# A change to a kernel

A Trainium2 kernel in Tile for eight cores. Each change is traced through the code before it is run; then its result is given, and at the end why.

## The inputs

From the reference program:

~~~python
D_MODEL = 2048
BATCH = 1
SEQ = 512
DEPTH = 1
RG_WIDTH = D_MODEL // 2
RG_BLOCKS = 16
RG_BLOCK_DIM = RG_WIDTH // RG_BLOCKS
RG_CONV = 4
RG_C = 8.0
ATTN_HEADS = 8
ATTN_HEAD_DIM = 64
ATTN_V_DIM = 2 * ATTN_HEAD_DIM
ATTN_QK_WIDTH = ATTN_HEADS * 2 * ATTN_HEAD_DIM
ATTN_WIDTH = ATTN_HEADS * ATTN_V_DIM
MIX_WIDTH = RG_WIDTH + ATTN_WIDTH
IN_WIDTH = 2 * RG_WIDTH + 2 * ATTN_QK_WIDTH + ATTN_WIDTH
IN_SPLITS = (RG_WIDTH, 2 * RG_WIDTH, 2 * RG_WIDTH + ATTN_QK_WIDTH, 2 * RG_WIDTH + 2 * ATTN_QK_WIDTH)
D_FF = 5632
FFN_CONV = 3
Q_BLOCK = 128
DEEPNORM_ALPHA = (2.0 * DEPTH) ** 0.25
DEEPNORM_BETA = (8.0 * DEPTH) ** -0.25
LN_EPS = 1e-5
RMS_EPS = 1e-5
kernel_name = "hymba_rglru_diffattn_alibi_convffn_deepnorm"
_drawn_inputs = setup_float32
def setup_float32(seed: int = 0) -> dict:
    key = jax.random.key(0)
    ks = jax.random.split(key, 24)
    f32 = jnp.float32
    nrm = lambda k, shape, s: jax.random.normal(k, shape, f32) * s
    a0 = jax.random.uniform(ks[9], (DEPTH, RG_WIDTH), f32, minval=0.9, maxval=0.999)
    return {
        "x": jax.random.normal(ks[0], (BATCH, SEQ, D_MODEL), f32),
        "w_in": nrm(ks[1], (DEPTH, D_MODEL, IN_WIDTH), D_MODEL ** -0.5),
        "rg_conv_w": nrm(ks[2], (DEPTH, RG_CONV, RG_WIDTH), RG_CONV ** -0.5),
        "rg_conv_b": nrm(ks[3], (DEPTH, RG_WIDTH), 0.01),
        "rg_gate_a_w": nrm(ks[4], (DEPTH, RG_BLOCKS, RG_BLOCK_DIM, RG_BLOCK_DIM), RG_BLOCK_DIM ** -0.5),
        "rg_gate_a_b": nrm(ks[5], (DEPTH, RG_WIDTH), 0.01),
        "rg_gate_x_w": nrm(ks[6], (DEPTH, RG_BLOCKS, RG_BLOCK_DIM, RG_BLOCK_DIM), RG_BLOCK_DIM ** -0.5),
        "rg_gate_x_b": nrm(ks[7], (DEPTH, RG_WIDTH), 0.01),
        "rg_lambda": jnp.log(a0) - jnp.log1p(-a0),
        "lam_q1": nrm(ks[10], (DEPTH, ATTN_HEAD_DIM), 0.1),
        "lam_k1": nrm(ks[11], (DEPTH, ATTN_HEAD_DIM), 0.1),
        "lam_q2": nrm(ks[12], (DEPTH, ATTN_HEAD_DIM), 0.1),
        "lam_k2": nrm(ks[13], (DEPTH, ATTN_HEAD_DIM), 0.1),
        "subln_g": 1.0 + nrm(ks[14], (DEPTH, ATTN_V_DIM), 0.02),
        "w_out": nrm(ks[15], (DEPTH, MIX_WIDTH, D_MODEL), MIX_WIDTH ** -0.5 * DEEPNORM_BETA),
        "ln_mix_g": 1.0 + nrm(ks[16], (DEPTH, D_MODEL), 0.02),
        "ln_mix_b": nrm(ks[17], (DEPTH, D_MODEL), 0.02),
        "w_up": nrm(ks[18], (DEPTH, D_MODEL, 2 * D_FF), D_MODEL ** -0.5),
        "ffn_conv_w": nrm(ks[19], (DEPTH, FFN_CONV, 2 * D_FF), FFN_CONV ** -0.5),
        "ffn_conv_b": nrm(ks[20], (DEPTH, 2 * D_FF), 0.01),
        "w_down": nrm(ks[21], (DEPTH, D_FF, D_MODEL), D_FF ** -0.5 * DEEPNORM_BETA),
        "ln_ffn_g": 1.0 + nrm(ks[22], (DEPTH, D_MODEL), 0.02),
        "ln_ffn_b": nrm(ks[23], (DEPTH, D_MODEL), 0.02),
    }
def setup_float32(seed=0):
    import zlib
    import numpy as np
    out = dict(_drawn_inputs(seed))
    spreads = {}
    factors = {'rg_conv_b': 23.838,
     'rg_gate_a_b': 200.0,
     'rg_gate_x_b': 187.259,
     'lam_q1': 8.0,
     'subln_g': 8.0,
     'ln_mix_g': 2.768,
     'ln_mix_b': 2.697,
     'ffn_conv_b': 8.0,
     'ln_ffn_g': 22.619,
     'ln_ffn_b': 23.016,
     'rg_gate_a_w': 3.454}
    for name, (base, spread) in spreads.items():
        noise = np.random.default_rng([zlib.crc32(name.encode()), seed]).standard_normal(out[name].shape)
        drawn = base * np.exp(spread * noise) if base else spread * noise
        out[name] = __import__('jax').numpy.asarray(drawn.astype(out[name].dtype))
    for name, factor in factors.items():
        out[name] = (out[name] * factor).astype(out[name].dtype)
    return out
def setup_inputs():
    return {k: jnp.asarray(v).astype(jnp.bfloat16) for k, v in setup_float32(0).items()}
~~~

## The kernel

This version passes the check below. Parts that the changes do not touch are left out, as marked.

~~~python
import math
from contextlib import ExitStack
import concourse.bass as bass
from concourse import mybir
ALL = [list(range(8))]
BF = mybir.dt.bfloat16
F32 = mybir.dt.float32
A = mybir.AluOpType
AF = mybir.ActivationFunctionType
AX = mybir.AxisListType
P = 128
S = 512
D = 2048
KT = D // P
RGW = 1024
DFF = 5632
FC = DFF // 8
ALPHA = 2.0 ** 0.25
LAM_INIT = 0.8 - 0.6 * math.exp(0.0)
# ... lines 20 to 30 stand in the diff
        tc.sbuf_pool(name="acts", bufs=1) as ap,
        tc.sbuf_pool(name="work", bufs=2) as wk,
        tc.psum_pool(name="psum", bufs=1) as pp,
    ):
        keep = ExitStack()
        keepall = ExitStack()
# ... lines 37 to 42 stand in the diff
        wiv = ins["w_in"][0, :, :].rearrange("(t p) f -> p t f", p=P)
        wo = wp.tile([P, 2, D], BF, name="wo")
        wu = wp.tile([P, KT, 2, FC], BF, name="wu")
        wuv = ins["w_up"][0, :, :].rearrange("(t p) (c f) -> p t c f", p=P, c=2)
        wdv = ins["w_down"][0, :, :]
        RX, RG, Q, K, V = range(5)
        flight = []
        def behind(dma, depth=3):
            if len(flight) >= depth:
                tc.add_manual_dep(dma.ins, flight[-depth].ins.name,
                                  mybir.DependencyInfo(mybir.DependencyClass.Sync, mybir.DependencyReason.DATA))
            flight.append(dma)
        def load_wi(b):
            behind(sy.dma_start(out=wi[b][:], in_=wiv[:, :, bass.ds(pid * P + b * RGW, P)]))
        for t in range(2):
            behind(sy.dma_start(out=xrow[t][:], in_=xv[:, t, :]))
        load_wi(K)
        for t in range(2, 4):
            behind(sy.dma_start(out=xrow[t][:], in_=xv[:, t, :]))
        load_wi(Q)
        load_wi(RX)
        load_wi(RG)
        load_wi(V)
        xres = ap.tile([P, 4, 256], BF, name="xres")
        for t in range(4):
            sy.dma_start(
# ... lines 69 to 71 left out
        for j in range(2):
            behind(sy.dma_start(out=wo[:, j, :], in_=ins["w_out"][0, bass.ds(pid * P + j * RGW, P), :]))
        FH = FC // 2
        for fh in range(2):
            for c in range(2):
                for dq in range(4):
                    behind(sy.dma_start(
                        out=wu[:, 4 * dq:4 * dq + 4, c, FH * fh:FH * fh + FH],
# ... lines 80 to 83 left out
        gp.memset(idf[:], 1.0)
        gp.affine_select(out=idf[:], in_=idf[:], compare_op=A.is_equal, fill=0.0, base=0,
                         pattern=[[-1, P]], channel_multiplier=1)
        gp.tensor_copy(idb[:], idf[:])
        vrow = cp.tile([9, P], BF, name="vrow")
        frow = cp.tile([4, 11 * P], BF, name="frow")
        gb8 = cp.tile([8, 4, 256], BF, name="gb8")
# ... lines 91 to 95 left out
        gp.dma_start(out=vrow[0:4, :], in_=ins["rg_conv_w"][0, :, mine])
        for i, nm in enumerate(["rg_conv_b", "rg_gate_a_b", "rg_gate_x_b", "rg_lambda"]):
            gp.dma_start(out=vrow[4 + i:5 + i, :], in_=ins[nm][0:1, mine])
        gp.dma_start(out=vrow[8:9, :], in_=ins["subln_g"][0:1, :])
        for i, nm in enumerate(["rg_gate_a_w", "rg_gate_x_w"]):
            gp.dma_start(out=wst[:, i, :],
                         in_=ins[nm][0, bass.ds(pid * 2, 2), :, :].rearrange("a i j -> (a i) j"))
        mneg = cp.tile([P, P], BF, name="mneg")
        gp.memset(mneg[:], 0.0)
        gp.affine_select(out=mneg[:], in_=mneg[:], compare_op=A.is_ge, fill=-1e30, base=0,
                         pattern=[[-1, P]], channel_multiplier=1)
        bones = cp.tile([P, P], F32, name="bones")
        gp.memset(bones[:], 1.0 / D)
        b3 = bones[:].rearrange("p (a b) -> p a b", b=8)
        gp.affine_select(out=b3, in_=b3, compare_op=A.is_ge, fill=0.0, base=0,
                         pattern=[[-8, 16], [0, 8]], channel_multiplier=1)
        gp.affine_select(out=b3, in_=b3, compare_op=A.is_ge, fill=0.0, base=7,
# ... lines 113 to 116 left out
        gp.memset(kp[:], 0.0)
        for r in (0, 64):
            gp.iota(kp[r:r + 1, :], pattern=[[P, 4], [0, P]], base=0, channel_multiplier=0,
                    allow_small_or_imprecise_dtypes=True)
            gp.iota(kp[r + 32:r + 33, :], pattern=[[0, 4], [1, P]], base=0, channel_multiplier=0,
                    allow_small_or_imprecise_dtypes=True)
        gp.memset(on64[:], 1.0)
# ... lines 124 to 129 left out
        for i, nm in enumerate(["lam_q1", "lam_k1", "lam_q2", "lam_k2"]):
            gp.dma_start(out=lqk[:, i, :], in_=ins[nm][0:1, :].to_broadcast([P, 64]))
        cw = ins["ffn_conv_w"][0, :, :].rearrange("k (c f) -> k c f", c=2)
        cb = ins["ffn_conv_b"][0:1, :].rearrange("k (c f) -> k c f", c=2)
        for r, n, src in ((0, 3, cw), (3, 1, cb)):
            gp.dma_start(out=frow[r:r + n, 0:1280].rearrange("k (c f) -> k c f", c=2),
                         in_=src[:, :, bass.ds(pid * FC, 640)])
            gp.dma_start(out=frow[r:r + n, 1280:1408].rearrange("k (c f) -> k c f", c=2),
                         in_=src[:, :, bass.ds(pid * FC + 640, 64)])
        for i, nm in enumerate(["ln_mix_g", "ln_mix_b", "ln_ffn_g", "ln_ffn_b"]):
            gp.dma_start(out=gb8[:, i, :], in_=ins[nm][0, :].rearrange("(g c) -> g c", g=8))
        ve.memset(wab[:], 0.0)
        ve.memset(wxb[:], 0.0)
        for i, w in enumerate((wab, wxb)):
            for j in range(2):
                ve.tensor_copy(w[64 * j:64 * j + 64, 64 * j:64 * j + 64], wst[64 * j:64 * j + 64, i, :])
        mhalf = cp.tile([P, 1], F32, name="mhalf")
        ve.memset(mhalf[:], -0.5)
        zeps = cp.tile([P, 2], F32, name="zeps")
        ve.memset(zeps[:, 0:1], 0.0)
        ve.memset(zeps[:, 1:2], EPS)
        tiny = cp.tile([P, 1], F32, name="tiny")
        ve.memset(tiny[:], 1e-30)
        xT = ep.tile([P, KT, S], BF, name="xT")
        qT = ep.tile([P, S], BF, name="qT")
        kT = ep.tile([P, S], BF, name="kT")
        vv = ep.tile([P, 4, P], BF, name="vv")
        rgx = ep.tile([P, S + 4], BF, name="rgx")
        hst = ep.tile([P, S], F32, name="hst")
        mixT = ep.tile([P, 2, S], BF, name="mixT")
        hT = ap.tile([P, KT, S + 2], BF, name="hT")
        hrow = ap.tile([P, 4, 256], F32, name="hrow")
        mrv = [ap.tile([P, 8, 256], BF, name=f"mrv{t}") for t in range(4)]
        cc = keep.enter_context(tc.collective(
            replica_groups=ALL, sems=12, shared_outs=[hT[:]] + [t[:] for t in mrv]))
        sems = iter(cc.sems)
# ... lines 166 to 174 stand in the diff
            pv = small([P, 9], BF)
            pe.transpose(pv[:], vrow[:], idb[0:9, 0:9])
            vcol = cp.tile([P, 9], F32, name="vcol")
            ve.tensor_copy(vcol[:], pv[:])
            dg = cp.tile([P, 4, P], BF, name="dg")
            for k in range(4):
                ve.tensor_scalar(dg[:, k, :], idb[:], vcol[:, k:k + 1], None, A.mult)
            t = cp.tile([P, 6], F32, name="lst")
            lam = vcol[:, 7:8]
            sc.activation(t[:, 0:1], lam, AF.Abs)
            sc.activation(t[:, 1:2], t[:, 0:1], AF.Exp, scale=-1.0)
            sc.activation(t[:, 2:3], t[:, 1:2], AF.Ln, bias=1.0)
            ve.tensor_scalar(t[:, 3:4], lam, 0.0, 4.0, A.min, A.mult)
            ls = cp.tile([P, 3], F32, name="ls")
            ve.scalar_tensor_tensor(ls[:, 0:1], t[:, 2:3], -4.0, t[:, 3:4], A.mult, A.add)
            ve.tensor_scalar(ls[:, 1:2], ls[:, 0:1], -1.0, None, A.mult)
            ve.tensor_scalar(ls[:, 2:3], ls[:, 0:1], 2.0, None, A.mult)
            pr = cp.tile([P, 2, 64], F32, name="lpr")
            l4 = lqk[:].rearrange("p (a b) d -> p a b d", b=2)
            ve.tensor_tensor(pr[:], l4[:, :, 0, :], l4[:, :, 1, :], A.mult)
            lsum = cp.tile([P, 2], F32, name="lsum")
            ve.tensor_reduce(lsum[:], pr[:], axis=AX.X, op=A.add)
            le = cp.tile([P, 2], F32, name="le")
            sc.activation(le[:], lsum[:], AF.Exp)
            nlam = cp.tile([P, 1], F32, name="nlam")
            ve.tensor_tensor(nlam[:], le[:, 1:2], le[:, 0:1], A.subtract)
            ve.tensor_scalar(nlam[:], nlam[:], LAM_INIT, None, A.subtract)
            sg = cp.tile([P, 1], F32, name="sg")
            ve.tensor_scalar(sg[:], vcol[:, 8:9], 1.0 - LAM_INIT, None, A.mult)
            hb2 = cp.tile([P, 2], F32, name="hb2")
            ve.tensor_scalar(hb2[:], vcol[:, 5:7], 0.5, None, A.mult)
            return vcol, dg, ls, nlam, sg, hb2
        def conv_columns():
            pf = small([P, 44], BF)
            for t in range(11):
                pe.transpose(pf[:, 4 * t:4 * t + 4], frow[:, P * t:P * t + P], idb[0:4, 0:4])
            fcol = cp.tile([P, 44], F32, name="fcol")
            ve.tensor_copy(fcol[:], pf[:])
            return fcol
        def ln_vectors():
            sel = cp.tile([8, P], BF, name="sel")
            gp.tensor_copy(sel[:].rearrange("g (a b) -> g a b", b=8),
                           idf[0:8, 0:8].unsqueeze(1).to_broadcast([8, 16, 8]))
            gb = cp.tile([P, 4, 256], F32, name="gb")
            for i in range(2):
                pg = spsum([P, 512])
                pe.matmul(pg[:], sel[:], gb8[:, 2 * i:2 * i + 2, :], start=True, stop=True)
# ... lines 222 to 228 stand in the diff
                dst = xT[:, 8 * hh:8 * hh + 8, t * P:t * P + P]
                if hh == 0:
# ... lines 231 to 246 stand in the diff
                    t = 2 * half + i
# ... lines 248 to 282 stand in the diff
                          start=(k == 0), stop=(k == 3))
# ... lines 284 to 290 stand in the diff
            yield 1
            r = ew.tile([P, 256], F32, name="r", bufs=1)
            xm = ew.tile([P, 256], F32, name="xm", bufs=1)
            th = ew.tile([P, 256], F32, name="th", bufs=1)
            ve.tensor_scalar(xm[:], pr[:, 0:256], vcol[:, 5:6], 0.0, A.add, A.min)
            sc.activation(th[:], pr[:, 0:256], AF.Tanh, bias=hb2[:, 0:1], scale=0.5)
            yield 1
            ve.scalar_tensor_tensor(th[:], th[:], -1.0, th[:], A.mult, A.max)
            sc.activation(xm[:], xm[:], AF.Exp)
            yield 1
# ... lines 301 to 306 stand in the diff
            tl = ew.tile([P, 256], F32, name="tl", bufs=1)
            sc.activation(tl[:], r[:], AF.Tanh, scale=ls[:, 1:2])
            yield 1
            a = ew.tile([P, 256], F32, name="a", bufs=1)
            e2 = ew.tile([P, 256], F32, name="e2", bufs=1)
            sc.activation(e2[:], r[:], AF.Exp, scale=ls[:, 2:3])
            yield 1
            ve.scalar_tensor_tensor(e2[:], e2[:], 1.0, tl[:], A.add, A.mult)
            sc.activation(a[:], r[:], AF.Exp, scale=ls[:, 0:1])
            yield 1
            sc.activation(e2[:], e2[:], AF.Sqrt, scale=0.25, bias=tiny[:])
            yield 1
            ve.tensor_tensor(e2[:], e2[:], iu[:], A.mult)
# ... lines 320 to 330 stand in the diff
            sc.activation(x2[:], g[:], AF.Square)
            yield 1
            ve.scalar_tensor_tensor(x2[:], x2[:], 0.044715, g[:], A.mult, A.mult)
            ve.tensor_tensor(x2[:], x2[:], g[:], A.add)
            yield 1
            sc.activation(x2[:], x2[:], AF.Tanh, scale=c)
            yield 1
# ... lines 338 to 357 stand in the diff
                s = ew.tile([P, 1], F32, name=f"sm{c}")
                sc.activation(pb[:, 0:W], ps[:, 0:W], AF.Exp, bias=mx[:], accum_out=s[:])
# ... lines 360 to 379 stand in the diff
            yield 1
            sq = ew.tile([P, P], F32, name="sq", bufs=1)
            ss = ew.tile([P, 2], F32, name="ss")
# ... lines 383 to 417 stand in the diff
            cc.wait_inc(sem, inc, acquire=[dst])
        def scatter_rows(dst, pb):
            send(dst[:], pb[:], rearrange="R (S p) (g c) -> S (p g) R c", sizes=dict(p=16, g=8))
        def fold_pe(rv):
            ps = big([P, 256])
            for r in range(8):
                pe.matmul(ps[:], idb[:], rv[:, r, :], start=(r == 0), stop=(r == 7))
            return ps[:]
        def fold_dve(rv):
            a4 = lw.tile([P, 4, 256], F32, name="a4", bufs=1)
            ve.tensor_tensor(a4[:], rv[:, 0:4, :], rv[:, 4:8, :], A.add)
            ve.tensor_tensor(a4[:, 0:2, :], a4[:, 0:2, :], a4[:, 2:4, :], A.add)
            ve.tensor_tensor(a4[:, 0, :], a4[:, 0, :], a4[:, 1, :], A.add)
            return a4[:, 0, :]
        def layernorm(res, sm, gi, dst):
# ... lines 433 to 459 stand in the diff
            yield 1
# ... lines 461 to 470 stand in the diff
            ve.scalar_tensor_tensor(t[:], ps[:, 1:257], col[1], t[:], A.mult, A.add)
            ve.scalar_tensor_tensor(dst, ps[:, 0:256], col[0], t[:], A.mult, A.add)
        def fcols(c, t):
            q = 4 * (10 if t == 5 else 5 * c + t)
            return [fcol[:, q + k:q + k + 1] for k in range(4)]
        def up(t, half):
            s0 = 256 * half
# ... lines 478 to 527 stand in the diff
            send(fin[t][:], ob[:], repeat="R q c -> S q R c")
# ... lines 529 to 580 stand in the diff
        lw = late.enter_context(tc.sbuf_pool(name="latework", bufs=2, reuse_waits="tile"))
        wd = lp.tile([P, 5, D], BF, name="wd")
        wd5 = lp.tile([64, D], BF, name="wd5")
        act = lp.tile([P, 5, S], BF, name="act")
        act5 = lp.tile([64, S], BF, name="act5")
# ... lines 586 to 607 stand in the diff
~~~

## The check

Each version is built for the chip and then run in the instruction-level simulator with its race detector on. The run must end, and the outputs must be finite and agree with the reference within bounds. A version can fail by a data race, a semaphore race, a deadlock, NaN or inf, wrong values, a read of memory that it has not written, or a refusal by the build. The simulator fills memory that was never written with NaN and refuses most reads of bytes that still belong to an earlier tile. Tile gives a tile its slot at its first write; tiles of one tag take their slots in the order in which the code first writes them, while other ready work may be reordered; a deadlock over slots is found when the kernel is built.

## Change 1, to the kernel above

~~~diff
--- before.py
+++ after.py
@@ -20,11 +20,109 @@
 EPS = 1e-5
 def input_shard_spec():
     return {"w_down": (None, ("core_a", "core_b", "hbm"), None)}
+class Plan:
+    HOP = 0.12
+    def __init__(self):
+        self.free = dict.fromkeys(("pe", "ve", "sc", "gp"), 0.0)
+        self.now = self.end = 0.0
+        self.events = {}
+        self.table = None
+        self.chains = []
+        self.slots = {"big": [0.0] * 3, "small": [0.0] * 3, "sps": [0.0] * 2}
+    def get(self, tag, n=1):
+        while len(self.slots[tag]) < n:
+            yield ("slot", tag, n)
+        self.slots[tag].sort()
+        for _ in range(n):
+            self.now = max(self.now, self.slots[tag].pop(0))
+    def put(self, tag, n=1):
+        self.slots[tag] += [self.end] * n
+    def op(self, eng, cost):
+        start = max(self.now, self.free[eng])
+        self.free[eng] = start + cost
+        self.end = max(self.end, start + cost)
+    def add(self, gen, rank=0):
+        self.chains.append([gen, rank, self.free["pe"], None])
+    def signal(self, name, delay=0.0):
+        self.events[name] = max(self.now, self.end) + delay
+    def at(self, name, when):
+        self.events[name] = when
+    def step(self, ch):
+        self.now = self.end = ch[2]
+        try:
+            w = next(ch[0])
+        except StopIteration:
+            self.chains.remove(ch)
+            return
+        if isinstance(w, (str, tuple)):
+            ch[3] = w
+            ch[2] = max(ch[2], self.end)
+        elif w == 0:
+            ch[2] = self.free["pe"]
+        else:
+            ch[2] = self.end + self.HOP
+    def run(self, last):
+        while last not in self.events:
+            ready = []
+            for ch in self.chains:
+                if isinstance(ch[3], tuple):
+                    free = sorted(self.slots[ch[3][1]])
+                    if len(free) < ch[3][2]:
+                        continue
+                    ch[2] = max(ch[2], free[ch[3][2] - 1] + self.HOP)
+                    ch[3] = None
+                elif ch[3] is not None:
+                    if ch[3] not in self.events:
+                        continue
+                    ch[2] = max(ch[2], self.events[ch[3]] + self.HOP)
+                    ch[3] = None
+                ready.append(ch)
+            assert ready, f"nothing can run before {last}"
+            t = self.free["pe"]
+            can = [ch for ch in ready if ch[2] <= t]
+            if not can:
+                self.free["pe"] = min(ch[2] for ch in ready)
+                continue
+            low = min(ch[1] for ch in can)
+            self.step(min((ch for ch in can if ch[1] == low), key=lambda ch: ch[2] if low == 0 else 0))
+class Planned:
+    TABLES = {"Exp": 0, "Tanh": 0, "Sqrt": 3, "Gelu_apprx_tanh": 11, "Ln": 5}
+    def __init__(self, plan, key, eng):
+        self.plan, self.key, self.eng = plan, key, eng
+    def __getattr__(self, name):
+        fn = getattr(self.eng, name)
+        if not callable(fn) or name.startswith("dma"):
+            return fn
+        def call(*a, **k):
+            res = fn(*a, **k)
+            out = a[0] if a else k["out"]
+            src = a[1] if len(a) > 1 else out
+            n = math.prod(out.shape[1:])
+            if name == "tensor_reduce":
+                n = math.prod(src.shape[1:])
+            if self.key == "pe":
+                cost = 0.00052 * n * (4 if src.dtype == F32 else 1)
+            elif self.key == "ve":
+                cost = 0.07 + 0.00104 * n * (2 if name == "tensor_tensor_scan" else 1)
+            elif self.key == "sc":
+                cost = 0.1 + 0.0008 * n + (0.1 if k.get("accum_out") is not None else 0)
+                tab = self.TABLES.get(getattr(a[2], "name", ""), None) if name == "activation" else None
+                if tab is not None and tab != self.plan.table:
+                    self.plan.table = tab
+                    cost += 1.28
+            else:
+                cost = 0.5
+            self.plan.op(self.key, cost)
+            return res
+        return call
 def kernel(tc, ins, outs):
     nc = tc.nc
     out = outs[0]
     pid = nc.partition_id()
-    sy, ve, sc, gp, pe = nc.sync, nc.vector, nc.scalar, nc.gpsimd, nc.tensor
+    plan = Plan()
+    sy = nc.sync
+    ve, sc, gp, pe = (Planned(plan, k, e) for k, e in
+                      (("ve", nc.vector), ("sc", nc.scalar), ("gp", nc.gpsimd), ("pe", nc.tensor)))
     with (
         tc.sbuf_pool(name="const", bufs=1) as cp,
         tc.sbuf_pool(name="wts", bufs=1) as wp,
@@ -37,6 +135,8 @@
         early = ExitStack()
         ep = early.enter_context(tc.sbuf_pool(name="early", bufs=1))
         ew = early.enter_context(tc.sbuf_pool(name="earlywork", bufs=2))
+        E = mybir.EngineType
+        keepall.enter_context(tc.manual_schedule(engines={E.PE, E.Activation, E.DVE, E.Pool}))
         xrow = [ep.tile([P, D], BF, name=f"xrow{t}") for t in range(4)]
         xv = ins["x"][0, :, :].rearrange("(t p) f -> p t f", p=P)
         wi = [ep.tile([P, KT, P], BF, name=f"wi{b}") for b in range(5)]
@@ -166,9 +266,9 @@
         ve.memset(rgx[:, 0:4], 0.0)
         ve.memset(hT[:, :, 0:2], 0.0)
         def big(shape=(P, 512), dt=F32):
-            return pp.tile(list(shape), dt, name="big", tag="big", bufs=4)
+            return pp.tile(list(shape), dt, name="big", tag="big", bufs=3)
         def small(shape, dt=F32):
-            return pp.tile(list(shape), dt, name="small", tag="small", bufs=2)
+            return pp.tile(list(shape), dt, name="small", tag="small", bufs=3)
         def spsum(shape, dt=F32):
             return pp.tile(list(shape), dt, name="sps", tag="sps", bufs=2)
         def columns():
@@ -222,7 +322,9 @@
                 sc.copy(gb[:, 2 * i:2 * i + 2, :], pg[:])
             return gb
         def transpose_x(t):
+            yield f"x{t}"
             for hh in range(2):
+                yield from plan.get("sps")
                 pt = spsum([P, 8, P], BF)
                 for j in range(8):
                     pe.transpose(pt[:, j, :], xrow[t][:, (8 * hh + j) * P:(8 * hh + j + 1) * P], idb[:])
@@ -231,16 +333,24 @@
                     ve.tensor_copy(dst, pt[:])
                 else:
                     sc.copy(dst, pt[:])
-                yield 1
+                plan.put("sps")
+                yield 0
+            plan.signal(f"xT{t}")
         def proj(b, half):
+            yield f"wi{b}"
+            yield f"xT{2 * half + 1}"
+            yield from plan.get("big")
             ps = big([P, 256])
             for kt in range(KT):
                 pe.matmul(ps[:], wi[b][:, kt, :], xT[:, kt, 256 * half:256 * half + 256],
                           start=(kt == 0), stop=(kt == KT - 1))
                 if kt % 4 == 3 and kt < KT - 1:
-                    yield 1
+                    yield 0
             return ps
         def proj_v(half):
+            yield f"wi{V}"
+            yield f"xT{2 * half + 1}"
+            yield from plan.get("big")
             ps = big([P, 2, P])
             for i in range(2):
                 for kt in range(KT):
@@ -248,35 +358,46 @@
                     pe.matmul(ps[:, i, :], xT[:, kt, t * P:t * P + P], wi[V][:, kt, :],
                               start=(kt == 0), stop=(kt == KT - 1))
                     if kt % 8 == 7:
-                        yield 1
+                        yield 0
+            yield 1
             sc.copy(vv[:, 2 * half:2 * half + 2, :], ps[:])
-            done.add(f"v{half}")
+            plan.put("big")
+            plan.signal(f"v{half}")
         def proj_k(half):
             ps = yield from proj(K, half)
+            yield 1
             ve.tensor_copy(kT[:, 256 * half:256 * half + 256], ps[:])
-            yield 1
+            plan.put("big")
+            plan.signal(f"k{half}")
         def proj_q(half):
             ps = yield from proj(Q, half)
+            yield 1
             sc.activation(qT[:, 256 * half:256 * half + 256], ps[:], AF.Copy, scale=0.125)
-            done.add(f"q{half}")
+            plan.put("big")
+            plan.signal(f"q{half}")
             yield 1
         def proj_rx(half):
             s0 = 256 * half
             ps = yield from proj(RX, half)
+            yield 1
             sc.copy(rgx[:, 4 + s0:4 + s0 + 256], ps[:])
-            done.add(f"rx{half}")
+            plan.put("big")
+            plan.signal(f"rx{half}")
             yield 1
         def proj_gate(half):
             ps = yield from proj(RG, half)
+            yield 1
             g = ew.tile([P, 256], F32, name="g", bufs=1)
             ve.tensor_copy(g[:], ps[:])
+            plan.put("big")
             gates[half] = g
-            done.add(f"rg{half}")
+            plan.signal(f"rg{half}")
             yield 1
         def rg_chain(half):
             s0 = 256 * half
-            yield from until(f"rx{half}")
-            yield 1
+            yield "cols"
+            yield f"rx{half}"
+            yield from plan.get("big")
             pc = big([P, 256])
             for k in range(4):
                 pe.matmul(pc[:], dg[:, k, :], rgx[:, 1 + k + s0:1 + k + s0 + 256],
@@ -284,7 +405,9 @@
             yield 1
             u = ew.tile([P, 256], BF, name="u", bufs=1)
             sc.activation(u[:], pc[:], AF.Identity, bias=vcol[:, 4:5])
-            yield 1
+            plan.put("big")
+            yield 1
+            yield from plan.get("big")
             pr = big([P, 512])
             pe.matmul(pr[:, 0:256], wab[:], u[:], start=True, stop=True)
             pe.matmul(pr[:, 256:512], wxb[:], u[:], start=True, stop=True)
@@ -301,6 +424,7 @@
             ve.scalar_tensor_tensor(r[:], th[:], 1.0, xm[:], A.add, A.mult)
             ig = ew.tile([P, 256], F32, name="ig", bufs=1)
             sc.activation(ig[:], pr[:, 256:512], AF.Tanh, bias=hb2[:, 1:2], scale=0.5)
+            plan.put("big")
             yield 1
             iu = ew.tile([P, 256], F32, name="iu", bufs=1)
             ve.scalar_tensor_tensor(iu[:], ig[:], 1.0, u[:], A.add, A.mult)
@@ -320,11 +444,11 @@
             init = 0.0 if half == 0 else hst[:, s0 - 1:s0]
             ve.tensor_tensor_scan(hst[:, s0:s0 + 256], a[:], e2[:], init, A.mult, A.add)
             yield 2
-            yield from until(f"gate{half}")
+            yield (f"gate{half}")
             ve.scalar_tensor_tensor(mixT[:, 0, s0:s0 + 256], hst[:, s0:s0 + 256], 0.5, ggs[half][:], A.mult, A.mult)
-            done.add(f"lru{half}")
+            plan.signal(f"lru{half}")
         def gate_chain(half):
-            yield from until(f"rg{half}")
+            yield (f"rg{half}")
             g = gates[half]
             x2 = ew.tile([P, 256], F32, name="x2", bufs=1)
             c = math.sqrt(2.0 / math.pi)
@@ -338,20 +462,28 @@
             gg = ew.tile([P, 256], F32, name="gg", bufs=1)
             ve.scalar_tensor_tensor(gg[:], x2[:], 1.0, g[:], A.add, A.mult)
             ggs[half] = gg
-            done.add(f"gate{half}")
+            plan.signal(f"gate{half}")
         def attn(i):
             W = (i + 1) * P
             q0 = i * P
             half = i // 2
-            yield from until(f"q{half}")
-            pbuf, nmx, sm = [], [], []
+            yield "cols"
+            yield f"q{half}"
+            yield f"k{half}"
+            if i % 2:
+                yield f"soft{i - 1}"
+            pss, pbuf, sm = [], [], []
+            yield from plan.get("sps", 2)
             for c in range(2):
                 ps = spsum([P, 512])
                 rows = slice(64 * c, 64 * c + 64)
                 pe.matmul(ps[:, 0:W], qT[rows, q0:q0 + P], kT[rows, 0:W], start=True, stop=False)
                 pe.matmul(ps[:, 0:W], on64[rows, :], al[rows, 0:W], start=False, stop=False)
                 pe.matmul(ps[:, q0:W], idb[:], mneg[:], start=False, stop=True)
-                yield 1
+                pss.append(ps)
+            yield 1
+            for c in range(2):
+                ps = pss[c]
                 mx = ew.tile([P, 1], F32, name=f"mx{c}")
                 ve.tensor_reduce(mx[:], ps[:, 0:W], axis=AX.X, op=A.max, negate=True)
                 pb = ew.tile([P, 512], F32, name=f"pb{c}")
@@ -360,20 +492,26 @@
                 pbuf.append(pb)
                 sm.append(s)
             yield 1
+            plan.signal(f"soft{i}")
+            plan.put("sps", 2)
             rr = ew.tile([P, 3], F32, name="rr")
             ve.reciprocal(rr[:, 0:1], sm[0][:])
             ve.reciprocal(rr[:, 1:2], sm[1][:])
             ve.scalar_tensor_tensor(rr[:, 2:3], rr[:, 1:2], sm[0][:], nlam[:], A.mult, A.mult)
             wb = ew.tile([P, 512], BF, name="wb")
             ve.scalar_tensor_tensor(wb[:, 0:W], pbuf[1][:, 0:W], rr[:, 2:3], pbuf[0][:, 0:W], A.mult, A.add)
-            yield 2
+            yield 1
+            yield from plan.get("small")
             pt = small([P, 4, P], BF)
             for kb in range(i + 1):
                 pe.transpose(pt[:, kb, :], wb[:, kb * P:kb * P + P], idb[:])
+            yield 1
             wT = ew.tile([P, 4, P], BF, name="wT")
             ve.tensor_copy(wT[:, 0:i + 1, :], pt[:, 0:i + 1, :])
-            yield from until(f"v{half}")
-            yield 1
+            plan.put("small")
+            yield 1
+            yield f"v{half}"
+            yield from plan.get("small")
             po = small([P, P])
             for kb in range(i + 1):
                 pe.matmul(po[:], wT[:, kb, :], vv[:, kb, :], start=(kb == 0), stop=(kb == i))
@@ -383,35 +521,44 @@
             sc.activation(sq[:], po[:], AF.Square, scale=rr[:, 0:1], accum_out=ss[:, 0:1])
             yield 1
             ve.tensor_scalar(ss[:, 0:1], ss[:, 0:1], 1.0 / P, EPS, A.mult, A.add)
+            yield 1
             gp.tensor_tensor(ss[:, 1:2], ss[:, 0:1], mhalf[:], A.pow)
-            yield 2
+            yield 1
             ob = ew.tile([P, P], BF, name="ob")
             ve.tensor_scalar(ob[:], po[:], rr[:, 0:1], ss[:, 1:2], A.mult, A.mult)
-            yield 1
+            plan.put("small")
+            yield 1
+            yield from plan.get("small")
             pq = small([P, P], BF)
             pe.transpose(pq[:], ob[:], idb[:])
             yield 1
             ve.tensor_scalar(mixT[:, 1, q0:q0 + P], pq[:], sg[:], None, A.mult)
-            done.add(f"attn{i}")
+            plan.put("small")
+            plan.signal(f"attn{i}")
         def evict(dst, src, i):
             if i % 2 == 0:
                 sc.copy(dst, src)
             else:
                 ve.tensor_copy(dst, src)
         def out_proj(t):
-            yield from until(f"lru{t // 2}")
-            yield from until(f"attn{t}")
-            yield 1
+            yield (f"lru{t // 2}")
+            yield (f"attn{t}")
+            yield "wo"
+            yield 0
             pb = wk.tile([P, D], BF, name="part", tag="part", bufs=2)
             for j in range(4):
+                yield from plan.get("big")
                 ps = big()
                 for k in range(2):
                     pe.matmul(ps[:], mixT[:, k, t * P:t * P + P], wo[:, k, 512 * j:512 * j + 512],
                               start=(k == 0), stop=(k == 1))
+                yield 0
+                plan.now = plan.free["pe"]
                 evict(pb[:, 512 * j:512 * j + 512], ps[:], j)
-                yield 1
+                plan.put("big")
+            yield 1
             scatter_rows(mrv[t], pb)
-            done.add(f"out{t}")
+            plan.signal(f"out{t}", 2.4)
         def send(dst, src, **how):
             sem = next(sems)
             inc = cc.remote_dma_broadcast_einops(dst, src, remote_sem=sem, **how)
@@ -433,27 +580,34 @@
             y = wk.tile([P, 256], F32, name="y")
             st = wk.tile([P, 2], F32, name="st")
             ve.scalar_tensor_tensor(y[:], res, ALPHA, sm, A.mult, A.add, accum_out=st[:, 0:1])
+            plan.put("big")
             yield 1
             ysq = wk.tile([P, 256], F32, name="ysq")
             sc.activation(ysq[:], y[:], AF.Square, accum_out=st[:, 1:2])
             yield 1
+            yield from plan.get("small")
             ps = small([P, 2])
             pe.matmul(ps[:], bones[:], st[:], start=True, stop=True)
             yield 1
             mv = wk.tile([P, 4], F32, name="mv")
             ve.tensor_tensor(mv[:, 0:2], ps[:], zeps[:], A.add)
+            plan.put("small")
             ve.scalar_tensor_tensor(mv[:, 2:3], mv[:, 0:1], mv[:, 0:1], mv[:, 1:2], A.mult, A.subtract,
                                     reverse1=True)
+            yield 1
             gp.tensor_tensor(mv[:, 3:4], mv[:, 2:3], mhalf[:], A.pow)
             ve.scalar_tensor_tensor(y[:], y[:], mv[:, 0:1], gb[:, gi, :], A.subtract, A.mult)
             yield 1
             ve.scalar_tensor_tensor(dst, y[:], mv[:, 3:4], gb[:, gi + 1, :], A.mult, A.add)
             yield 1
         def mix_norm(t):
-            yield from until(f"out{t}")
+            yield "gb"
+            yield f"out{t}"
+            yield from plan.get("big")
             fold = fold_pe(mrv[t])
             yield 1
             yield from layernorm(xres[:, t, :], fold, 0, hrow[:, t, :])
+            yield from plan.get("small")
             pt = small([P, 2, P])
             for j in range(2):
                 pe.transpose(pt[:, j, :], hrow[:, t, j * P:j * P + P], idf[:])
@@ -461,10 +615,11 @@
             hb = wk.tile([P, KT, 16], BF, name="hb")
             ve.tensor_copy(hb[:].rearrange("d (g j) p -> d j p g", j=2),
                            pt[:].rearrange("d j (p g) -> d j p g", g=8))
+            plan.put("small")
             for q in range(2):
                 send(hT[:, 8 * q:8 * q + 8, 2 + t * P:2 + t * P + P].rearrange("d t (r s) -> d t r s", r=8),
                      hb[:, 8 * q:8 * q + 8, :], repeat="R d t s -> S d t R s")
-            done.add(f"mn{t}")
+            plan.signal(f"ag{t}", 2.4)
         def conv(ps, col, dst, tmp_dt=F32):
             t = lw.tile([P, 256], F32, name="cv", bufs=3)
             sc.activation(t[:], ps[:, 2:258], AF.Identity, bias=col[3], scale=col[2])
@@ -478,50 +633,61 @@
             gt = lw.tile([P, 256], BF, name="gt")
             if t < 5:
                 for c in range(2):
+                    yield from plan.get("big")
                     ps = big([P, 258])
                     for kt in range(KT):
                         pe.matmul(ps[:], wu[:, kt, c, t * P:t * P + P], hT[:, kt, s0:s0 + 258],
                                   start=(kt == 0), stop=(kt == KT - 1))
-                        if kt % 4 == 3 and kt < KT - 1:
-                            yield 1
+                        if kt % 4 == 3:
+                            yield 0
+                    plan.now = plan.free["pe"]
                     o = lw.tile([P, 256], BF, name=f"cvo{c}")
                     conv(ps, fcols(c, t), o[:])
+                    plan.put("big")
                     if c == 0:
                         sc.activation(gt[:], o[:], AF.Gelu_apprx_tanh)
                     else:
                         ve.tensor_tensor(act[:, t, s0:s0 + 256], gt[:], o[:], A.mult)
-                    yield 1
+                    yield 0
             else:
+                yield from plan.get("big")
                 ps = big([P, 258])
                 for kt in range(KT):
                     pe.matmul(ps[:], wu5[:, kt, :, :].rearrange("p c f -> p (c f)"), hT[:, kt, s0:s0 + 258],
                               start=(kt == 0), stop=(kt == KT - 1))
-                    if kt % 4 == 3 and kt < KT - 1:
-                        yield 1
+                    if kt % 4 == 3:
+                        yield 0
+                plan.now = plan.free["pe"]
                 o = lw.tile([P, 256], BF, name="cvo0")
                 conv(ps, fcols(0, 5), o[:])
+                plan.put("big")
                 sc.activation(gt[0:64, :], o[0:64, :], AF.Gelu_apprx_tanh)
                 ve.tensor_tensor(act5[:, s0:s0 + 256], gt[0:64, :], o[64:128, :], A.mult)
-                yield 1
+                yield 0
         def down(t):
             pb = wk.tile([P, D], BF, name="part", tag="part", bufs=2)
             sl = slice(t * P, t * P + P)
             for j in range(4):
+                yield from plan.get("big")
                 ps = big()
                 cs = slice(512 * j, 512 * j + 512)
                 for k in range(5):
                     pe.matmul(ps[:], act[:, k, sl], wd[:, k, cs], start=(k == 0), stop=False)
                     if k % 2:
-                        yield 1
+                        yield 0
                 pe.matmul(ps[:], act5[:, sl], wd5[:, cs], start=False, stop=True)
+                yield 0
+                plan.now = plan.free["pe"]
                 evict(pb[:, cs], ps[:], j)
-                yield 1
+                plan.put("big")
+            yield 0
+            plan.now = max(plan.free["ve"], plan.free["sc"])
             scatter_rows(frv[t], pb)
-            done.add(f"down{t}")
+            plan.signal(f"down{t}", 2.4)
         def final_norm(t):
-            yield from until(f"down{t}")
+            yield (f"down{t}")
             ob = lw.tile([P, 256], BF, name="fo")
-            yield 6
+            yield from plan.get("big")
             fold = fold_pe(frv[t])
             yield 1
             yield from layernorm(hrow[:, t, :], fold, 2, ob[:])
@@ -529,52 +695,53 @@
             sy.dma_start(
                 out=out[0, t * P:t * P + P, :].rearrange("(r p) (g c) -> (p g) r c", r=8, g=8),
                 in_=fin[t][:])
-        done = set()
+            plan.signal(f"fin{t}")
         gates, ggs = {}, {}
-        def until(ev):
-            while ev not in done:
-                yield 1
-        class Side:
-            def __init__(self, *gens):
-                self.gens, self.wait, self.over = list(gens), 0, False
-            def tick(self):
-                if self.wait > 0:
-                    self.wait -= 1
-                while self.wait == 0 and self.gens:
-                    try:
-                        self.wait = next(self.gens[0]) or 1
-                    except StopIteration:
-                        self.gens.pop(0)
-        sides = []
-        def tick():
-            for sd in sides:
-                sd.tick()
-            sides[:] = [sd for sd in sides if sd.gens]
-        def drive(*gens):
-            for g in gens:
-                for n in g:
-                    for _ in range(n or 1):
-                        tick()
-        def after(n, *gens):
-            def w():
-                yield n
-            return Side(*[x for g in gens for x in (g, w())])
-        def pause(n):
-            yield n
-        E = mybir.EngineType
-        order = keepall.enter_context(tc.manual_schedule(engines={E.Pool}))
-        drive(transpose_x(0), transpose_x(1))
-        drive(proj_k(0), proj_q(0))
-        vcol, dg, ls, nlam, sg, hb2 = columns()
-        drive(proj_rx(0), proj_gate(0), gate_chain(0), rg_chain(0), proj_v(0))
-        drive(attn(0), attn(1))
-        drive(out_proj(0), out_proj(1))
-        gb = ln_vectors()
-        drive(mix_norm(0), mix_norm(1))
-        drive(transpose_x(2), transpose_x(3), proj_k(1), proj_q(1), proj_rx(1), proj_gate(1))
-        drive(gate_chain(1), rg_chain(1), proj_v(1), attn(2), attn(3), out_proj(2), out_proj(3))
-        fcol = conv_columns()
-        drive(mix_norm(2), mix_norm(3))
+        for ev, when in (("x0", 3.2), ("x1", 4.8), ("wi3", 7.7), ("x2", 9.2), ("x3", 10.8), ("wi2", 13.7),
+                         ("wi0", 16.7), ("wi1", 19.7), ("wi4", 22.6), ("wo", 27.0), ("vecs", 13.0),
+                         ("gb8", 22.0), ("frow", 20.0)):
+            plan.at(ev, when)
+        for key in plan.free:
+            plan.free[key] = 0.0
+        vcol, dg, ls, nlam, sg, hb2 = [None] * 6
+        def setup():
+            nonlocal vcol, dg, ls, nlam, sg, hb2
+            yield "vecs"
+            yield from plan.get("small")
+            vcol, dg, ls, nlam, sg, hb2 = columns()
+            plan.put("small")
+            plan.signal("cols")
+        def setup2():
+            nonlocal gb, fcol
+            yield "gb8"
+            yield from plan.get("sps", 2)
+            gb = ln_vectors()
+            plan.put("sps", 2)
+            plan.signal("gb")
+            yield "frow"
+            yield from plan.get("small")
+            fcol = conv_columns()
+            plan.put("small")
+            yield 0
+        gb = fcol = None
+        mains = [transpose_x(0), transpose_x(1), proj_k(0), transpose_x(2), transpose_x(3), proj_q(0),
+                 proj_rx(0), proj_gate(0), proj_v(0), proj_k(1), proj_q(1), proj_rx(1), proj_gate(1),
+                 proj_v(1)]
+        for i, g in enumerate(mains):
+            plan.add(g, 10 + i)
+        plan.add(setup(), 5)
+        for half in range(2):
+            plan.add(rg_chain(half))
+            plan.add(gate_chain(half))
+            plan.add(attn(2 * half))
+            plan.add(attn(2 * half + 1))
+            if half == 0:
+                plan.add(setup2(), 9)
+            for t in (2 * half, 2 * half + 1):
+                plan.add(out_proj(t), 1)
+                plan.add(mix_norm(t))
+        plan.run("out3")
+        plan.run("ag0")
         early.close()
         late = ExitStack()
         lp = late.enter_context(tc.sbuf_pool(name="late", bufs=1, reuse_waits="tile"))
@@ -586,22 +753,37 @@
         wu5 = lp.tile([P, KT, 2, 64], BF, name="wu5")
         frv = [lp.tile([P, 8, 256], BF, name=f"frv{t}") for t in range(4)]
         fin = [lp.tile([P, 8, 256], BF, name=f"fin{t}") for t in range(4)]
-        drive(up(0, 0), up(1, 0))
-        for k in range(6):
-            d = sy.dma_start(out=wd[:, k, :], in_=wdv[P * k:P * k + P, :]) if k < 5 else \
-                sy.dma_start(out=wd5[:], in_=wdv[640:704, :])
-            behind(d, 2)
-        drive(up(2, 0), up(3, 0))
-        ve.tensor_copy(wu5[:], wu[:, :, :, 640:704])
-        drive(up(4, 0), up(5, 0))
-        drive(until("mn3"))
+        def downs():
+            sy_prev = None
+            for k in range(6):
+                d = sy.dma_start(out=wd[:, k, :], in_=wdv[P * k:P * k + P, :]) if k < 5 else \
+                    sy.dma_start(out=wd5[:], in_=wdv[640:704, :])
+                behind(d, 2)
+        def ups(half):
+            yield f"ag{2 * half + 1}"
+            for t in range(6):
+                if half == 0 and t == 2:
+                    downs()
+                if half == 0 and t == 4:
+                    ve.tensor_copy(wu5[:], wu[:, :, :, 640:704])
+                yield from up(t, half)
+            plan.signal(f"up{half}")
+        plan.add(ups(0), 20)
+        plan.run("up0")
+        plan.run("ag3")
         keep.close()
         cc = late.enter_context(tc.collective(
             replica_groups=ALL, sems=8, shared_outs=[t[:] for t in frv + fin]))
         sems = iter(cc.sems)
-        drive(down(0), down(1))
-        drive(up(0, 1), up(1, 1), final_norm(0), up(2, 1), final_norm(1))
-        drive(up(3, 1), up(4, 1), up(5, 1), down(2), down(3))
-        drive(final_norm(2), final_norm(3))
+        def rest():
+            yield from down(0)
+            yield from down(1)
+            yield from ups(1)
+            yield from down(2)
+            yield from down(3)
+        plan.add(rest(), 20)
+        for t in range(4):
+            plan.add(final_norm(t))
+        plan.run("fin3")
         late.close()
         keepall.close()
~~~

### Trace

1. Hunks in order.
- `Plan` and `Planned` are added. They model times while the kernel is traced, and every ve/sc/gp/pe call but the DMAs is forwarded with a cost.
- `manual_schedule` moves to the start and covers PE, Activation, DVE and Pool, where it was Pool alone.
- PSUM tags: `big` goes from 4 to 3, `small` from 2 to 3, `sps` stays 2.
- The generators take `plan.get`/`plan.put` tokens and name the events they need. `until`, `Side`, `drive` and `done` go.
- `attn` computes both score tiles before softmax; odd `i` waits for `soft{i-1}`.
- The driver becomes chains with ranks, run to `out3`, `ag0`, `up0`, `ag3`, `fin3`.

2. PSUM space. 3 + 3 + 2 = 8 tiles of one bank each. The largest shapes are `[P, 512]` F32 and `[P, 8, P]` BF, both 2048 bytes. The Trainium skill's page "PSUM — Partial Sum Buffer" gives 8 banks of 2 KiB per partition, so the sum fits exactly.

3. Does `Planned` break a call? `gp.affine_select(out=..., in_=...)` has no positional arguments, so `out = k["out"]` and `src = out`. `ve.memset(x, 0.0)` sets `src = 0.0`, but `src` is inspected only for `tensor_reduce` and "pe". `activation` always passes its function third. DMA names return the raw method. `nonlocal gb, fcol` binds to `gb = fcol = None` in `kernel`. These calls are well formed.

4. Four engines now follow emission order. A cycle needs a dependence that points forward in emission: a first write in a slot whose old reader is emitted later. Do the PSUM tokens prevent this? `proj_q`: put follows the copy. `rg_chain`: `pc` is put after `u`; `pr` is put after `ig`, its third and last reader. `attn`: the pair is put after both `Exp` calls; `pt` after `wT`; `po` after `ob`, which follows the `Square`; `pq` after the mixT write. `layernorm`: the fold is put after `y`, the stats after the first `mv` and before an op that reads only `mv`. `ln_vectors` allocates two `sps` under `get("sps", 2)`. Every put stands after the last reader, so a slot is always free in emission order.

5. Can the tokens themselves stall? A projection holding `big` yields only 0 or 1 and needs PE time. `rg_chain` puts `pc` before it asks for `pr`. `layernorm` puts `big` before asking for `small`. `attn` asks for `small` holding none. No chain holds one token of a tag while it waits for another.

6. SBUF work tiles have no tokens. Suspicion: `rr` has 2 buffers; `attn(2)` does not wait for `attn(0)`, which parks at `v0` with `rr` still to be read by `ob` on DVE. If `attn(2)` emits its `reciprocal` first, DVE waits on itself. Running the plan: `xT1` at 5.98, `k0` at 11.42, `xT3` at 12.15. `k1` starts at 12.27; `setup` at 13.33 loads ACT to about 17.37 (three table switches). `q0` occupies PE from 13.87 to 16.00, `k1` ends at 16.53, and `q1` gets one of its four chunks by 17.06. `rx0` (rank 16) then goes first, ending its matmuls about 19.59; `gate0` becomes ready at 19.82.

7. Continuing: attn0 scores are at 18.13, attn1 at 19.59, `rx0` is signalled at 20.0, and `rg_chain(0)` starts at 20.3. The three `big` slots are held by `q1`, `gate0` and `pr`. `pr` is put near 24.36, once `ig` is emitted at about 23.4. `gate0` ends about 23.9. `v0` (rank 18) takes that slot before `q1` (rank 20) proceeds and runs about 24.4 to 26.6. `q1` still owes three chunks, so `q1` is near 28.4 against `v0` near 27. `attn(0)` emits `ob` about 1.4 after `v0`; `attn(2)` emits `rr` about 2.7 after `q1`. The order is `ob` first, by over 2 units. The suspicion does not come true on this plan, which is deterministic at trace time.

8. Tiles with `bufs=1`, among them `u`, `r`, `th`, `iu`, `g`, `gg`. `rx1` follows `q1` by another 2.1 of PE, so `u` of half 1 is about 31; `rg_chain(0)` passed `iu` at about 25 and its scan by about 29. `g` of half 1 is later still, near 33, while `gate_chain(0)` ended near 28. `gg` of half 1 comes after `lru0`. The scan of half 1 reads `hst[:, s0 - 1:s0]`, already emitted by half 0.

9. Moved reads. `proj` waits only for `xT{2 * half + 1}`; the lower tile has the lower rank and earlier event, so it is emitted first. `attn(2)` reads kT 0:384 after `k1`, and `k0` came at 11.4. `vv` blocks 0 and 1 need `v0`, emitted before `v1`. `vcol`, `nlam` and `ls` are used only after "cols"; `gb` after "gb". `fcol` is set when `setup2` passes "frow", right after its first half, well before `ups`.

10. Matmul groups interleave now. Does a start clear another group? Concurrent chains hold different tiles, hence different banks. Within `proj_v` and `pr` two groups share a bank, but the first stops before the second starts, and written data stay: the skill's PSUM page says the bits are cleared, not the data.

11. `early.close()`. `run("out3")` implies all `attn`, `lru` and `gate` chains were emitted; of the SBUF pools `mix_norm` uses `wk`, `ap`, `cp` only. So no later access reaches an early tile. `wd` loads come at `t == 2` of `ups(0)`, inside the late pool, before `down(0)`.

12. Collectives. First group: 4 scatters plus 4 × 2 gathers = 12, matching `sems=12`; second: 4 + 4 = 8. `run("ag3")` precedes `keep.close()`, and `mix_norm(2)` precedes 3. Every core traces the same plan, so `next(sems)` pairs alike. How the collective entry orders remote writes is not printed, but its place is the same.

13. Tail. `part` has 2 buffers; `down` runs serially in `rest`, each scatter emitted before the next. `run("fin3")` stops at the last signal; `down(2)` is signalled a whole `down` before `down(3)`, so `fin0` to `fin2` are emitted. `act` halves written by `ups(1)` are disjoint from those of `down(0)` and `down(1)`.

14. Weighing: the riskiest access is the third `rr`, written by `attn(2)` with no explicit wait on `attn(0)`; the ranks of `proj_v(0)` and `proj_q(1)` in `mains` close it by the order in step 7. Arithmetic is unchanged. The forecast is a pass, with slot deadlock the leading remaining risk.

Verdict before the run: it passes the check (chance of passing: 75 in 100).

### Result

The version passed the check.

## Why change 1 passed

A near version deadlocked:

~~~text
concourse.bass_interp.DeadlockException: Deadlock detected!
Tile small_916 (needed by I-917, InstMatmult from kernel.py::82) is waiting for a slot of tag 'small' (without tag= or offset=, a tile's tag is its name) of pool 'psum' (bufs=2); all of that tag's slots are held by small_902, small_906.
If the tiles on a line above must be live at the same time, raise bufs= for their tag or give some of them another tag.
Core 0, ins I-922, InstTensorTensor from kernel.py::82 deadlocked waiting for instruction I-917, InstMatmult from kernel.py::82 to complete in instruction I-922
[cut]
~~~

From that version to this one (the hunks that bear on the fault; 23 others are left out):

~~~diff
--- before.py
+++ after.py
@@ -29,4 +29,13 @@
         self.table = None
         self.chains = []
+        self.slots = {"big": [0.0] * 3, "small": [0.0] * 3, "sps": [0.0] * 2}
+    def get(self, tag, n=1):
+        while len(self.slots[tag]) < n:
+            yield ("slot", tag, n)
+        self.slots[tag].sort()
+        for _ in range(n):
+            self.now = max(self.now, self.slots[tag].pop(0))
+    def put(self, tag, n=1):
+        self.slots[tag] += [self.end] * n
     def op(self, eng, cost):
         start = max(self.now, self.free[eng])
@@ -46,5 +55,5 @@
             self.chains.remove(ch)
             return
-        if isinstance(w, str):
+        if isinstance(w, (str, tuple)):
             ch[3] = w
             ch[2] = max(ch[2], self.end)
@@ -57,5 +66,11 @@
             ready = []
             for ch in self.chains:
-                if ch[3] is not None:
+                if isinstance(ch[3], tuple):
+                    free = sorted(self.slots[ch[3][1]])
+                    if len(free) < ch[3][2]:
+                        continue
+                    ch[2] = max(ch[2], free[ch[3][2] - 1] + self.HOP)
+                    ch[3] = None
+                elif ch[3] is not None:
                     if ch[3] not in self.events:
                         continue
@@ -252,7 +267,7 @@
         ve.memset(hT[:, :, 0:2], 0.0)
         def big(shape=(P, 512), dt=F32):
-            return pp.tile(list(shape), dt, name="big", tag="big", bufs=4)
+            return pp.tile(list(shape), dt, name="big", tag="big", bufs=3)
         def small(shape, dt=F32):
-            return pp.tile(list(shape), dt, name="small", tag="small", bufs=2)
+            return pp.tile(list(shape), dt, name="small", tag="small", bufs=3)
         def spsum(shape, dt=F32):
             return pp.tile(list(shape), dt, name="sps", tag="sps", bufs=2)
@@ -472,4 +502,5 @@
             ve.scalar_tensor_tensor(wb[:, 0:W], pbuf[1][:, 0:W], rr[:, 2:3], pbuf[0][:, 0:W], A.mult, A.add)
             yield 1
+            yield from plan.get("small")
             pt = small([P, 4, P], BF)
             for kb in range(i + 1):
@@ -478,6 +509,8 @@
             wT = ew.tile([P, 4, P], BF, name="wT")
             ve.tensor_copy(wT[:, 0:i + 1, :], pt[:, 0:i + 1, :])
+            plan.put("small")
             yield 1
             yield f"v{half}"
+            yield from plan.get("small")
             po = small([P, P])
             for kb in range(i + 1):
@@ -494,9 +527,12 @@
             ob = ew.tile([P, P], BF, name="ob")
             ve.tensor_scalar(ob[:], po[:], rr[:, 0:1], ss[:, 1:2], A.mult, A.mult)
-            yield 1
+            plan.put("small")
+            yield 1
+            yield from plan.get("small")
             pq = small([P, P], BF)
             pe.transpose(pq[:], ob[:], idb[:])
             yield 1
             ve.tensor_scalar(mixT[:, 1, q0:q0 + P], pq[:], sg[:], None, A.mult)
+            plan.put("small")
             plan.signal(f"attn{i}")
         def evict(dst, src, i):
@@ -543,8 +581,10 @@
             st = wk.tile([P, 2], F32, name="st")
             ve.scalar_tensor_tensor(y[:], res, ALPHA, sm, A.mult, A.add, accum_out=st[:, 0:1])
+            plan.put("big")
             yield 1
             ysq = wk.tile([P, 256], F32, name="ysq")
             sc.activation(ysq[:], y[:], AF.Square, accum_out=st[:, 1:2])
             yield 1
+            yield from plan.get("small")
             ps = small([P, 2])
             pe.matmul(ps[:], bones[:], st[:], start=True, stop=True)
@@ -552,4 +592,5 @@
             mv = wk.tile([P, 4], F32, name="mv")
             ve.tensor_tensor(mv[:, 0:2], ps[:], zeps[:], A.add)
+            plan.put("small")
             ve.scalar_tensor_tensor(mv[:, 2:3], mv[:, 0:1], mv[:, 0:1], mv[:, 1:2], A.mult, A.subtract,
                                     reverse1=True)
@@ -563,7 +604,9 @@
             yield "gb"
             yield f"out{t}"
+            yield from plan.get("big")
             fold = fold_pe(mrv[t])
             yield 1
             yield from layernorm(xres[:, t, :], fold, 0, hrow[:, t, :])
+            yield from plan.get("small")
             pt = small([P, 2, P])
             for j in range(2):
@@ -573,4 +616,5 @@
             ve.tensor_copy(hb[:].rearrange("d (g j) p -> d j p g", j=2),
                            pt[:].rearrange("d j (p g) -> d j p g", g=8))
+            plan.put("small")
             for q in range(2):
                 send(hT[:, 8 * q:8 * q + 8, 2 + t * P:2 + t * P + P].rearrange("d t (r s) -> d t r s", r=8),
@@ -657,13 +708,19 @@
             nonlocal vcol, dg, ls, nlam, sg, hb2
             yield "vecs"
+            yield from plan.get("small")
             vcol, dg, ls, nlam, sg, hb2 = columns()
+            plan.put("small")
             plan.signal("cols")
         def setup2():
             nonlocal gb, fcol
             yield "gb8"
+            yield from plan.get("sps", 2)
             gb = ln_vectors()
+            plan.put("sps", 2)
             plan.signal("gb")
-            yield 0
+            yield "frow"
+            yield from plan.get("small")
             fcol = conv_columns()
+            plan.put("small")
             yield 0
         gb = fcol = None
~~~

The place most likely to break is PSUM slots. `manual_schedule` now fixes emission order on PE, Activation, DVE and Pool, so a tile must not be first written where every slot of its tag is held and the holders' last readers stand behind that write, by emission order or by data.

The near version had no tokens and `small` had `bufs=2`. Its message says `small_916`, needed by matmul I-917, waited while `small_902` and `small_906` held both slots, and InstTensorTensor I-922 waited for I-917. Since the wait never ends, the remaining accesses of both holders must stand behind I-917, by emission order or by data; the message does not name them. The only tensor-tensor instruction in the printed code that reads a `small` tile is `ve.tensor_tensor(mv[:, 0:2], ps[:], zeps[:], A.add)`, so I-922 points to the `ps` of `layernorm` as the tile that I-917 writes.

Here `yield from plan.get("small")` suspends the chain until a token exists, and each `plan.put("small")` follows the last reader: after `wT`, `ob`, the `mixT` write, the first `mv` operation and `hb`. `setup` and `setup2` take tokens too. Three tokens match `bufs=3`, and 3 + 3 + 2 tiles fill the eight banks. Raising `small` to 3 alone, without tokens: not run.

The deciding rule, that a first write needs a slot whose holder's readers can already finish, comes from the check's text and the message. By the check's text a deadlock over slots is found at build, so the near version never came to the simulated run.

On a chip. No chip run of this version is shown, and a pass in the simulator leaves that open.

The trace in hindsight. Step 4 decided it: every `put` follows the tile's last reader.

Step 6 is false on times. "`k0` at 11.42": the DVE copy in `transpose_x(2)` starts at the chain's 9.32, so `k0` is 10.79. "`xT3` at 12.15" is 12.08, and "`k1` starts at 12.27" is 12.20. "`setup` at 13.33" is stepped at 13.26. `k1` then takes its fourth chunk before `q0` is ready at 13.82: "`q0` occupies PE from 13.87 to 16.00" is 14.33 to 16.46, and "`k1` ends at 16.53" is 14.33.

The first chunk of `q1` ends at 17.00, not 17.06, and the 11.4 for `k0` in step 9 repeats the error.

The times in steps 7 and 8 rest on that model and are rough. Step 7 is also false on order: when the matmuls of `gate0` end, at 23.85, `q1`, `gate0` and `pr` hold all three `big` slots, so `v0` waits for one and `q1` takes two more chunks first. `q1` owes one chunk, not three, when `v0` starts at about 24.94, and `v0` and `q1` are signalled at about 28.2 and 28.5. `ob` of `attn(0)` is still emitted before `rr` of `attn(2)`.

In step 11 "implies" is too strong: `out_proj(3)` names only `lru1`, `attn3` and `wo`, and that `attn(2)` and `out_proj(2)` are emitted by then comes from the plan's order. Step 12 left the collective's ordering open. The pass settles the `rr` doubt at the build.

To carry over. When a change fixes emission order on several engines, check for each PSUM tag that no tile is first written where every slot of its tag is held and the holders' last readers stand behind that write, by emission order or by data, and that the token count is not above `bufs`.
